# A change to a kernel

A Trainium2 kernel in Tile for eight cores. Each change is traced through the code before it is run; then its result is given, and at the end why.

## The inputs

From the reference program:

~~~python
D_MODEL = 1024
BATCH = 1
SEQ = 256
DEPTH = 2
HEAD_DIM = 64
RET_HEADS = 4
RET_DIM = RET_HEADS * HEAD_DIM
SSD_HEADS = 8
SSD_HEAD_DIM = 64
SSD_INNER = SSD_HEADS * SSD_HEAD_DIM
SSD_GROUPS = 2
SSD_STATE = 64
SSD_CONV = 4
SSD_CONV_DIM = SSD_INNER + 2 * SSD_GROUPS * SSD_STATE
SB_HEADS = 4
SB_DIM = SB_HEADS * HEAD_DIM
D_MIX = RET_DIM + SSD_INNER + SB_DIM
IN_SPLITS = (RET_DIM, RET_DIM, RET_DIM, RET_DIM, SSD_INNER, SSD_CONV_DIM, SSD_HEADS, SB_DIM, SB_DIM, SB_DIM)
D_IN = 4 * RET_DIM + SSD_INNER + SSD_CONV_DIM + SSD_HEADS + 3 * SB_DIM
CHUNK = 128
Q_BLOCK = 128
D_FF = 3584
N_EXPERTS = 8
TOP_K = 2
ROPE_BASE = 10000.0
EPS = 1e-6
N_DENSE = (DEPTH + 1) // 2
N_MOE = DEPTH // 2
kernel_name = 'hybrid_retention_ssd_stickbreaking_moe'
_drawn_inputs = setup_float32
def setup_float32(seed: int = 0) -> dict:
    key = jax.random.key(0)
    ks = jax.random.split(key, 20)
    f32 = jnp.float32
    nrm = lambda k, shape, fan: jax.random.normal(k, shape, f32) * (fan ** -0.5)
    gain = lambda k, shape: 1.0 + 0.02 * jax.random.normal(k, shape, f32)
    dt = jnp.exp(jax.random.uniform(ks[6], (DEPTH, SSD_HEADS), f32) * (math.log(0.1) - math.log(0.001)) + math.log(0.001))
    return {
        'x': jax.random.normal(ks[0], (BATCH, SEQ, D_MODEL), f32),
        'norm1_w': gain(ks[1], (DEPTH, D_MODEL)),
        'w_in': nrm(ks[2], (DEPTH, D_MODEL, D_IN), D_MODEL),
        'ret_norm_w': gain(ks[3], (DEPTH, RET_DIM)),
        'ssd_conv_w': nrm(ks[4], (DEPTH, SSD_CONV, SSD_CONV_DIM), SSD_CONV),
        'ssd_conv_b': 0.01 * jax.random.normal(ks[5], (DEPTH, SSD_CONV_DIM), f32),
        'ssd_dt_bias': dt + jnp.log(-jnp.expm1(-dt)),
        'ssd_a_log': jnp.log(jax.random.uniform(ks[7], (DEPTH, SSD_HEADS), f32, 1.0, 16.0)),
        'ssd_d': gain(ks[8], (DEPTH, SSD_HEADS)),
        'ssd_norm_w': gain(ks[9], (DEPTH, SSD_INNER)),
        'w_out': nrm(ks[10], (DEPTH, D_MIX, D_MODEL), D_MIX),
        'norm2_w': gain(ks[11], (DEPTH, D_MODEL)),
        'ffn_w_gate': nrm(ks[12], (N_DENSE, D_MODEL, D_FF), D_MODEL),
        'ffn_w_up': nrm(ks[13], (N_DENSE, D_MODEL, D_FF), D_MODEL),
        'ffn_w_down': nrm(ks[14], (N_DENSE, D_FF, D_MODEL), D_FF),
        'moe_router': nrm(ks[15], (N_MOE, D_MODEL, N_EXPERTS), D_MODEL),
        'moe_w_gate': nrm(ks[16], (N_MOE, N_EXPERTS, D_MODEL, D_FF), D_MODEL),
        'moe_w_up': nrm(ks[17], (N_MOE, N_EXPERTS, D_MODEL, D_FF), D_MODEL),
        'moe_w_down': nrm(ks[18], (N_MOE, N_EXPERTS, D_FF, D_MODEL), D_FF),
        'final_norm_w': gain(ks[19], (D_MODEL,)),
    }
def setup_float32(seed=0):
    import zlib
    import numpy as np
    out = dict(_drawn_inputs(seed))
    spreads = {}
    factors = {'ret_norm_w': 3.046, 'ssd_conv_b': 3.13, 'ssd_d': 3.156, 'final_norm_w': 2.837}
    for name, (base, spread) in spreads.items():
        noise = np.random.default_rng([zlib.crc32(name.encode()), seed]).standard_normal(out[name].shape)
        drawn = base * np.exp(spread * noise) if base else spread * noise
        out[name] = jnp.asarray(drawn.astype(out[name].dtype))
    for name, factor in factors.items():
        out[name] = (out[name] * factor).astype(out[name].dtype)
    return out
def setup_inputs():
    return {k: jnp.asarray(v).astype(jnp.bfloat16) for k, v in setup_float32(0).items()}
~~~

## The kernel

This version passes the check below. Parts that the changes do not touch are left out, as marked.

~~~python
import ml_dtypes
import numpy as np
import concourse.bass as bass
from concourse import mybir
AF = mybir.ActivationFunctionType
OP = mybir.AluOpType
AX = mybir.AxisListType
BF = mybir.dt.bfloat16
F32 = mybir.dt.float32
I32 = mybir.dt.int32
EIGHT = ("core_a", "core_b", "hbm")
EPS = 1e-6
NEG = -1e30
CAP = 128
NBUF = 14
EXPLN = "natural_log_exp_and_others"
SILU = "silu_and_others"
def input_shard_spec():
    return {
        "norm2_w": (None, EIGHT),
        "ret_norm_w": (None, ("core_a", "core_b")),
        "ssd_dt_bias": (None, EIGHT),
# ... lines 23 to 60 left out
def kernel(tc, ins, outs):
# ... lines 62 to 71 left out
    with tc.sbuf_pool(name="cst", bufs=1) as cst, tc.sbuf_pool(name="wbig", bufs=1) as wb, \
            tc.sbuf_pool(name="wk", bufs=1) as wk, tc.psum_pool(name="ps", bufs=1) as pp:
        TAGS = {"A": 4, "B": 2, "C": 1, "W": 1}
        cyc = [0]
        def ps(cols=512, dt=F32, tag=None):
            if tag is None:
                tag = "AAAABBC"[cyc[0] % 7]
                cyc[0] += 1
            return pp.tile([128, cols], dt, name="ps" + tag, tag=tag, bufs=TAGS[tag])
        def wt(shape, dt, name, tag=None, bufs=1):
            return wk.tile(shape, dt, name=name, tag=tag or name, bufs=bufs)
        def cs(shape, dt, name, tag=None):
            return cst.tile(shape, dt, name=name, tag=tag or name, bufs=1)
        def PRE(name):
            tc.keep_in_program_order(nc.scalar.preload_act_table_set(name))
# ... lines 87 to 96 left out
        WD = [[], []]
        trig = cs([128, 256], F32, "trig")
        half_ = 2312 * blk + 64 * hq
        def load_win(l):
            src = w_in[l].rearrange("(k p) e -> p k e", p=128)
            wa = wb.tile([128, 2, 8, 256], BF, name=f"wa_{l}", tag="wbuf", bufs=NBUF)
            wc = wb.tile([128, 4096], BF, name=f"wc_{l}", tag="wbuf", bufs=NBUF)
# ... lines 104 to 106 left out
            rec = WD[l].append
            def ld(dst, src_):
                rec(e.dma_start(out=dst, in_=src_))
            ld(wv[:, :, 64:65], src[:, :, bass.ds(2304 + pid, 1)])
# ... lines 111 to 134 left out
        CV = ((64, 23, 64 * pid), (0, 23, 640 + 64 * grp), (0, 13, 512 + 64 * grp))
        for (c0, r0, off) in CV:
            nc.gpsimd.dma_start(out=st_[r0 + 8:r0 + 10, c0:c0 + 64], in_=cvb[:, bass.ds(off, 64)])
        W = [load_win(0)]
        ident = cs([128, 128], F32, "ident")
        identb, iotab = idb[:, 0:128], idb[:, 128:256]
        ownb, lgam, dbias, kscale, rneg, vmean = pct[:, 0:8], pct[:, 8:9], pct[:, 9:10], pct[:, 10:11], pct[:, 11:12], pct[:, 13:14]
# ... lines 142 to 153 left out
        WOD = [[], []]
        def load_wout(l):
            wo = cs([128, 8, 128], BF, f"wo_{l}")
            s = ins["w_out"][l]
            WOD[l].append(nc.sync.dma_start(out=wo[64:128, :, :], in_=s[256:768, :].rearrange("(r p) d -> p r d", p=64)))
            WOD[l].append(nc.sync.dma_start(out=wo[0:64, 0:4, :], in_=s[0:256, :].rearrange("(r p) d -> p r d", p=64)))
            WOD[l].append(nc.sync.dma_start(out=wo[0:64, 4:8, :], in_=s[768:1024, :].rearrange("(r p) d -> p r d", p=64)))
            return wo
        def load_gu(tag, src, cols):
            t = wb.tile([128, 8, 512], BF, name=tag, tag="wbuf", bufs=NBUF)
            s = src.rearrange("(k p) f -> p k f", p=128)
            for q in range(4):
                PF.append(nc.sync.dma_start(out=t[:, 2 * q:2 * q + 2, 0:cols], in_=s[:, 2 * q:2 * q + 2, 0:cols]))
            return t
        def load_dn(src, rows):
            t = wb.tile([128, 4, 1024], BF, name="wd", tag="wbuf", bufs=NBUF)
            nf = rows // 128
            for q in range(nf):
                PF.append(nc.sync.dma_start(out=t[:, q, :], in_=src[q * 128:(q + 1) * 128, :]))
            if rows % 128:
                PF.append(nc.sync.dma_start(out=t[0:rows % 128, nf, :], in_=src[nf * 128:rows, :]))
            return t
# ... lines 176 to 180 left out
        WO = [load_wout(0)]
        PF = []
        FG = load_gu("wg", ins["ffn_w_gate"][0], 448)
        nc.sync.dma_start(out=FG[:, :, 448:512], in_=ins["ffn_w_up"][0].rearrange("(k p) f -> p k f", p=128)[:, :, 384:448])
        FU = load_gu("wu", ins["ffn_w_up"][0], 384)
        FD0 = len(PF)
        FD = load_dn(ins["ffn_w_down"][0], 448)
        FD1 = len(PF)
        WO.append(load_wout(1))
        MG, MU, MD = [], [], []
# ... lines 191 to 203 left out
        SYNC = mybir.DependencyInfo(mybir.DependencyClass.Sync, mybir.DependencyReason.DATA)
        nxt = [FD1 + 2]
        def gate(dmas, ins_):
            for d in dmas:
                tc.add_manual_dep(d.ins, ins_.ins.name, SYNC, reason="load window")
        def window(n, ins_):
            gate(PF[nxt[0]:nxt[0] + n], ins_)
            nxt[0] += n
# ... lines 212 to 214 left out
        def warm(n):
            for _ in range(n):
                i = nc.tensor.matmul(pw[:, 0:512], lhsT=identb, rhs=wmt[:], start=True, stop=True)
                tc.keep_in_program_order(i)
        def pow_rstd(out, in_):
            nc.scalar.activation(out, in_, AF.Ln, bias=epsb[0:out.shape[0], :])
            nc.scalar.activation(out, out, AF.Exp, scale=-0.5)
        def halves(x, n, tag):
            h = wt([128, 2, n], BF, tag)
            nc.vector.tensor_copy(h[:, 0, :], x)
            nc.vector.tensor_tensor(out=h[:, 1, :], in0=x, in1=h[:, 0, :], op=OP.subtract)
            return h
        def spread(p, h, col, c0):
            for q in range(2):
                nc.tensor.matmul(p[:, c0:c0 + 128], lhsT=h[:, q, col:col + 1].to_broadcast([128, 128]), rhs=identb, start=(q == 0), stop=(q == 1))
        def bcast(h, tag, ptag=None):
            p = ps(tag=ptag)
            for i in range(2):
                spread(p, h, i, i * 128)
            sb = wt([128, 256], F32, tag)
            nc.scalar.copy(sb[:], p[:, 0:256])
            return sb
# ... lines 237 to 243 left out
        def exchange(out_t, in_t, a2a=False):
            kw = {"rearrange": "R p S f -> S p R f"} if a2a else {"repeat": "R p f -> S p R f"}
            xn_[0] += 1
            with tc.collective(replica_groups=G8, shared_outs=[out_t], sems=1, stream=f"x{xn_[0]}") as cc:
                (r,) = cc.sems
                inc = cc.remote_dma_broadcast_einops(out_t, in_t, remote_sem=r, **kw)
                cc.wait_inc(r, inc, acquire=[out_t])
        def stats(gat, c0, n):
            v = gat[:, :, c0:c0 + 4].bitcast(F32)
            ss = wt([128, 2], F32, f"ss{n}")
            nc.vector.tensor_reduce(out=ss[:], in_=v.rearrange("p r b -> p b r"), op=OP.add, axis=AX.X)
            rs = wt([128, 2], F32, f"rs{n}")
            pow_rstd(rs[:], ss[:])
            return rs
        def ssq_pay(sq, scale_col, lo, hi, dst, ptag=None):
            p = ps(tag=ptag)
            for b in range(2):
                nc.tensor.matmul(p[:, b:b + 1], lhsT=sq[lo:hi, b * 128:(b + 1) * 128], rhs=scale_col[lo:hi, :], start=True, stop=True)
            return nc.vector.tensor_copy(dst, p[:, 0:2])
# ... lines 263 to 269 left out
        with tc.manual_schedule(engines={mybir.EngineType.PE, mybir.EngineType.DVE, mybir.EngineType.Activation}):
# ... lines 271 to 292 left out
        iota = cs([128, 128], F32, "iota")
# ... lines 294 to 304 left out
        ee = cs([128, 512], F32, "ee")
        def cmp(e, out, op, mul=1.0):
            e.tensor_scalar(out=out, in0=iota[:], scalar1=pidx[:, 0:1], scalar2=mul, op0=op, op1=OP.mult)
        nc.vector.tensor_copy(pidx[:], idb[:, 256:257])
# ... lines 309 to 326 left out
        def decay():
            nc.scalar.activation(dec[:, 0:128], far[:, 0:128], AF.Exp, scale=lgam, bias=dbias2[:, 0:1])
            nc.scalar.activation(dec[:, 128:256], far[:, 128:256], AF.Exp, scale=lgam, bias=dbias)
            nc.gpsimd.tensor_copy(dec[:, 256:384], dec[:, 0:128])
            cmp(nc.gpsimd, striub[:], OP.is_gt)
# ... lines 332 to 339 left out
        def conv_rows():
            pprm = ps(1024, BF, tag="B")
            nc.tensor.transpose(pprm[:, 0:64], st_[:, :], identb[0:64, 0:64])
            nc.vector.tensor_copy(prm[:], pprm[:, 0:64])
        def conv_diag1(k):
            nc.vector.tensor_scalar(out=dg1[0][:, k, :], in0=identb[0:64, 0:64], scalar1=prm[0:64, 13 + k:14 + k], scalar2=None, op0=OP.mult)
        def conv_diag():
            for k in range(4):
                nc.scalar.mul(dg2[0][:, k, :], identb, prm[:, 23 + k:24 + k])
        def conv_rest():
            nc.vector.tensor_scalar(out=dgd[0][64:128, :], in0=identb[64:128, 64:128], scalar1=sc[64:128, 2, 0:1], scalar2=None, op0=OP.mult)
            nc.vector.tensor_scalar(out=ncb1[:, 0, :], in0=prm[:, 21:23], scalar1=-1.0, scalar2=None, op0=OP.mult)
            nc.vector.tensor_scalar(out=ncb1[:, 1, :], in0=prm[:, 31:33], scalar1=-1.0, scalar2=None, op0=OP.mult)
        def own_x():
            for b in range(2):
                nc.tensor.matmul(pw[:, 128 + b * 128:256 + b * 128], lhsT=xtok[:, b, bass.ds(128 * pid, 128)], rhs=identb, start=True, stop=True)
            return nc.scalar.copy, (xres[:], pw[:, 128:384])
        def late_params():
            nc.tensor.matmul(pw[:, 0:5], lhsT=stl[0:5, :], rhs=identb[0:5, 0:5], start=True, stop=True)
        def mixer(l, xT, rs, xres):
            w1, wqk, wv = W[l]
            V, A, T, G = nc.vector, nc.scalar, nc.tensor, nc.gpsimd
            mm = dict(skip_group_check=True)
            def proj(wt_, c0, m=128, tag=None):
                p = ps(tag=tag)
                for k in range(8):
                    T.matmul(p[0:m, 0:256], lhsT=wt_[:, k, c0:c0 + m], rhs=xT[:, k, 0:256], start=(k == 0), stop=(k == 7))
                return p
# ... lines 368 to 402 left out
            def scores(p, start):
                T.matmul(p[:, 0:256], lhsT=kk[:, 0:128], rhs=qa[:], start=start, stop=True, **mm)
                T.matmul(p[:, 256:384], lhsT=kk[:, 128:256], rhs=qa[:, 128:256], start=False, stop=True, **mm)
            def weigh(p, v, w, lo=0, first=True):
                T.matmul(p[lo:lo + 64, 0:256], lhsT=v[:, 0, :], rhs=w[:, 0:256], start=first, stop=False, **mm)
                T.matmul(p[lo:lo + 64, 128:256], lhsT=v[:, 1, :], rhs=w[:, 256:384], start=False, stop=True, **mm)
            def fill(n):
                for _ in range(n):
                    T.matmul(pw[:, 128:512], lhsT=identb, rhs=wmt[:, 0:384], start=True, stop=True)
            with tc.manual_schedule(engines={mybir.EngineType.PE, mybir.EngineType.DVE, mybir.EngineType.Activation}):
# ... lines 413 to 449 left out
                pa = ps(tag="B")
# ... lines 451 to 466 left out
                pc2 = ps(tag="B")
# ... lines 468 to 482 left out
                pk = ps(tag="A")
# ... lines 484 to 494 left out
                px = ps(1024, BF, tag="B")
                for b in range(2):
                    T.transpose(px[:, b * 64:(b + 1) * 64], cx[64:128, b * 128:(b + 1) * 128], identb[64:128, 64:128])
                pcb = ps(tag="B")
                T.matmul(pcb[:, 0:256], lhsT=bs[:, 0:128], rhs=cx[0:64, :], start=True, stop=True)
# ... lines 500 to 504 left out
                A.activation(ez[:], ez[:], AF.Ln, bias=1.0)
                V.tensor_tensor(out=zp[:], in0=pz[:, 0:384], in1=sbm[:], op=OP.add)
                V.tensor_tensor(out=st[:], in0=pz[:, 0:384], in1=dec[:], op=OP.mult)
                A.activation(zm[:], zp[:], AF.Abs)
                A.activation(zm[:], zm[:], AF.Exp, scale=-1.0)
                A.activation(zm[:], zm[:], AF.Ln, bias=1.0)
                A.activation(ez[:], ez[:], AF.Exp, scale=-1.0)
                V.tensor_tensor(out=xdt[:], in0=px[:, 0:128].rearrange("p (b c) -> p b c", b=2), in1=dt_[:].rearrange("p (b o) -> p b o", o=1).to_broadcast([128, 2, 64]), op=OP.mult)
                V.tensor_tensor(out=mt[:], in0=pcb[:, 0:384], in1=lt[:], op=OP.mult)
                V.scalar_tensor_tensor(out=sp[:], in0=zp[:], scalar=0.0, in1=zm[:], op0=OP.max, op1=OP.add)
                V.tensor_tensor(out=ez[:], in0=ez[:], in1=zr[:], op=OP.mult)
                if l == 0:
                    V.tensor_copy(prl[:], pw[:, 0:5])
                T.matmul(pz[:, 0:384], lhsT=identb, rhs=sbm[:], start=False, stop=True, **mm)
                pr = ps(tag="A")
                weigh(pr, vc, st)
                A.activation(sqr[:], pr[0:64, 0:256], AF.Square)
                py = ps(tag="A")
                T.matmul(py[64:128, 0:256], lhsT=dgd[l][64:128, :], rhs=cx[64:128, :], start=True, stop=False, **mm)
                weigh(py, xdt, mt, 64, False)
                pvr = ps(tag="A")
# ... lines 526 to 536 left out
                V.tensor_tensor(out=gr[:], in0=gr[:], in1=rr[:], op=OP.mult)
                po = ps(tag="B")
                weigh(po, bv, ww)
                if l == 0:
                    cp, args = own_x()
                    cp(*args)
                ssq_pay(sqs, s256, 64, 128, pay[:, 256:260].bitcast(F32), "B")
                rin = V.tensor_tensor(out=pay[0:64, 0:256], in0=gr[:], in1=po[0:64, 0:256], op=OP.add)
            if l == 0:
                for d in rare:
                    gate([d], rin)
            warm(7)
            window(6 if l == 0 else 8, rin)
            mg32 = wt([128, 8, 130], F32, f"mg{l}", "E1" if l else "E0")
            exchange(mg32[:], pay32[:])
            mg = mg32[:].bitcast(BF)
            sv = mg[:, :, 256:260].bitcast(F32)
            gs = wt([128, 4], F32, "gs")
            wo = WO[l]
            t0 = wt([128, 256], F32, "t0")
            t1 = wt([128, 256], F32, "t1")
            xn = wt([128, 256], F32, f"xmix{l}")
            with tc.manual_schedule(engines={mybir.EngineType.PE, mybir.EngineType.DVE, mybir.EngineType.Activation}):
                pp2, p0, p1, gb = ps(tag="A"), ps(tag="A"), ps(tag="A"), ps(tag="A")
                T.matmul(pp2[:, 0:256], lhsT=ident[:], rhs=xres[:], start=True, stop=False)
                for g in range(2):
                    V.tensor_reduce(out=gs[:, 2 * g:2 * g + 2], in_=sv[:, 4 * g:4 * g + 4, :].rearrange("p r b -> p b r"), op=OP.add, axis=AX.X)
                pow_rstd(gs[:], gs[:])
                for r in range(4):
# ... lines 566 to 571 left out
                for b in range(2):
                    for g in range(2):
                        spread(gb, gh, 2 * g + b, (2 * b + g) * 128)
                A.copy(t0[:], p0[:, 0:256])
                A.copy(t1[:], p1[:, 0:256])
                cb = [slice(b * 128, (b + 1) * 128) for b in range(2)]
                for b in range(2):
                    V.tensor_tensor(out=t0[:, cb[b]], in0=t0[:, cb[b]], in1=gb[:, b * 256:b * 256 + 128], op=OP.mult)
                    V.tensor_tensor(out=t1[:, cb[b]], in0=t1[:, cb[b]], in1=gb[:, b * 256 + 128:b * 256 + 256], op=OP.mult)
                for b in range(2):
                    V.tensor_tensor(out=t0[:, cb[b]], in0=t0[:, cb[b]], in1=t1[:, cb[b]], op=OP.add)
                for b in range(2):
                    V.tensor_tensor(out=xn[:, cb[b]], in0=pp2[:, cb[b]], in1=t0[:, cb[b]], op=OP.add)
            return xn
        sent = []
        def send_x(x, wcol, n):
            pay32 = wt([128, 130], F32, f"payx{n}")
            pay = pay32[:].bitcast(BF)
            sq = wt([128, 256], BF, "sqx")
            for b in range(2):
                nc.scalar.activation(sq[:, b * 128:(b + 1) * 128], x[:, b * 128:(b + 1) * 128], AF.Square)
            nc.vector.tensor_scalar(out=pay[:, 0:256], in0=x[:], scalar1=wcol, scalar2=None, op0=OP.mult)
            rin = ssq_pay(sq, s1024, 0, 128, pay[:, 256:260].bitcast(F32))
            sent.append(rin)
            if n == 1:
                gate(WOD[1], rin)
                gate(WD[1], rin)
                window(7, rin)
            else:
                window(20, rin)
            warm(9 if n == 1 else 6)
            g32 = wt([128, 8, 130], F32, f"gx{n}", "E0" if n == 2 else "E1")
            exchange(g32[:], pay32[:])
            return g32[:].bitcast(BF)
        x1 = mixer(0, xT0, rs0, xres)
        h1 = send_x(x1, n2o[:, 0:1], 1)
        late = [nc.gpsimd.tensor_scalar(out=dg2[1][:, k, :], in0=identb, scalar1=prm[:, 27 + k:28 + k], scalar2=None, op0=OP.mult) for k in range(4)]
        late += [nc.gpsimd.tensor_scalar(out=dg1[1][:, k, :], in0=identb[0:64, 0:64], scalar1=prm[0:64, 17 + k:18 + k], scalar2=None, op0=OP.mult) for k in range(4)]
        late.append(nc.gpsimd.tensor_scalar(out=dgd[1][64:128, :], in0=identb[64:128, 64:128], scalar1=sc[64:128, 2, 1:2], scalar2=None, op0=OP.mult))
        late.append(nc.gpsimd.tensor_scalar(out=rtr[:], in0=rt_b[:], scalar1=n2o[:, 1:2], scalar2=None, op0=OP.mult))
        for i in late:
            gate([i], sent[0])
        act = wt([128, 4, 256], BF, "act0", "J2")
        rb1 = wt([128, 256], F32, "rb")
        with tc.manual_schedule(engines={mybir.EngineType.PE, mybir.EngineType.DVE, mybir.EngineType.Activation}):
            pd = [ps(tag="A") for _ in range(4)]
            rs1 = stats(h1, 256, 1)
            rh1 = halves(rs1[:], 2, "rh1")
            nc.scalar.preload_act_table_set(SILU)
            def ffn_up(j, tag):
                m = 128 if j < 3 else 64
                pgu = ps(tag=tag)
                for k in range(8):
                    nc.tensor.matmul(pgu[:, 0:256], lhsT=FG[:, k, j * 128:(j + 1) * 128], rhs=h1[:, k, 0:256], start=(k == 0), stop=(k == 7))
                if j == 3:
                    pb = ps(tag="B")
                    for i in range(2):
                        spread(pb, rh1, i, i * 128)
                    nc.vector.tensor_copy(rb1[:], pb[:, 0:256])
                else:
                    for k in range(8):
                        nc.tensor.matmul(pgu[:, 256:512], lhsT=FU[:, k, j * 128:(j + 1) * 128], rhs=h1[:, k, 0:256], start=(k == 0), stop=(k == 7))
                fa = wt([128, 256], F32, "fa", bufs=2)
                nc.vector.tensor_tensor(out=fa[0:m], in0=pgu[0:m, 0:256], in1=rb1[0:m], op=OP.mult)
                nc.scalar.activation(fa[0:m], fa[0:m], AF.Silu)
                up = pgu[:, 256:512] if j < 3 else pgu[64:128, 0:256]
                nc.vector.tensor_tensor(out=act[0:m, j, :], in0=up, in1=fa[0:m], op=OP.mult)
            def ffn_down(j):
                m = 128 if j < 3 else 64
                for d in range(8):
                    nc.tensor.matmul(pd[d // 2][:, (d % 2) * 256:(d % 2) * 256 + 256], lhsT=FD[0:m, j, d * 128:(d + 1) * 128], rhs=act[0:m, j, :],
                                     start=(j == 3 and d % 2 == 0), stop=(j == 2), skip_group_check=True)
            ffn_up(3, "B")
            ffn_up(0, "C")
# ... lines 646 to 648 left out
            for j in range(3):
                ffn_down(j)
        fpay = wt([128, 8, 256], BF, "fpay", "P1")
        for q in range(4):
            dst = fpay[:, 2 * q:2 * q + 2, :]
            src = pd[q][:, :].rearrange("p (a t) -> p a t", a=2)
            if q % 2:
                rin = nc.vector.tensor_copy(dst, src)
            else:
                nc.scalar.copy(dst, src)
        window(4, rin)
        warm(8)
        frec = wt([128, 8, 256], BF, "frec", "E2")
        exchange(frec[:], fpay[:], a2a=True)
        PRE(EXPLN)
        pf = ps()
        for b in range(2):
            for r in range(8):
                nc.tensor.matmul(pf[:, b * 128:(b + 1) * 128], lhsT=identb, rhs=frec[:, r, b * 128:(b + 1) * 128], start=(r == 0), stop=(r == 7))
        x2 = wt([128, 256], F32, "x2")
        for c_ in (slice(0, 128), slice(128, 256)):
            nc.vector.tensor_tensor(out=x2[:, c_], in0=pf[:, c_], in1=rb1[:, c_], op=OP.mult)
        for c_ in (slice(0, 128), slice(128, 256)):
            nc.vector.tensor_tensor(out=x2[:, c_], in0=x2[:, c_], in1=x1[:, c_], op=OP.add)
        h2 = send_x(x2, n1o, 2)
        rs2 = stats(h2, 256, 2)
        x3 = mixer(1, h2, rs2, x2)
        sq = wt([128, 256], BF, "sqx")
        for b in range(2):
            nc.scalar.activation(sq[:, b * 128:(b + 1) * 128], x3[:, b * 128:(b + 1) * 128], AF.Square)
        mpay32 = wt([128, 146], F32, "mpay")
        mpay = mpay32[:].bitcast(BF)
        pt = ps()
        for b in range(2):
            nc.tensor.transpose(pt[:, b * 128:(b + 1) * 128], x3[:, b * 128:(b + 1) * 128], ident[:])
        pl = ps()
# ... lines 685 to 688 left out
        nc.vector.tensor_tensor(out=mpay[:, 0:256].rearrange("p (b d) -> p b d", b=2), in0=pt[:, 0:256].rearrange("p (b d) -> p b d", b=2),
                                in1=n2row[:].rearrange("p (o d) -> p o d", o=1).to_broadcast([128, 2, 128]), op=OP.mult)
        rin = nc.scalar.copy(mpay[:, 256:292].bitcast(F32), pl[:, 0:18])
        window(len(PF), rin)
        x3t = wt([128, 256], F32, "x3t")
        nc.scalar.copy(x3t[:], pt[:, 0:256])
        yT = [ps(tag="A"), ps(tag="A")]
        pg = [ps(tag="A"), ps(tag="A")]
        pu = [ps(tag="B"), ps(tag="B")]
        for t in pg + pu + yT:
            tc.keep_in_program_order(nc.tensor.matmul(t[:], lhsT=identb, rhs=wmt[:], start=True, stop=True))
        warm(7)
        mgx32 = wt([128, 8, 146], F32, "mgx", "E2")
        exchange(mgx32[:], mpay32[:])
        mgx = mgx32[:].bitcast(BF)
        V, A, T, G = nc.vector, nc.scalar, nc.tensor, nc.gpsimd
        st18 = wt([128, 18], F32, "st18")
        lgr = st18[:, 2:18].rearrange("p (b e) -> p b e", b=2)
        pro = wt([128, 2, 8], F32, "pro")
        le = wt([128, 2], F32, "le")
        top = wt([128, 2, 8], F32, "top")
        msko = wt([128, 2], BF, "msko")
        mskb = wt([128, 2, 8], BF, "mskb")
        posb = wt([128, 2, 8], BF, "posb")
        poso = wt([128, 2], F32, "poso")
        oh = wt([128, 2, CAP], BF, "oh")
        cnt = wt([128, 1], I32, "cnt")
        cmx = wt([128, 1], I32, "cmx")
        rs3 = wt([128, 2], F32, "rs3")
        hn = wt([128, 2, 8, 128], BF, "hn", "P1")
        hg = wt([128, 8, CAP], BF, "hg")
        ge = wt([128, 2], F32, "ge")
        g2_ = wt([128, 2], F32, "g2_")
        geh = wt([128, 2, 2], BF, "geh")
        gslot = wt([128, 1], F32, "gslot")
        with tc.manual_schedule(engines={mybir.EngineType.PE, mybir.EngineType.DVE, mybir.EngineType.Activation}):
            pq = ps(tag="C")
            V.tensor_reduce(out=st18[:], in_=mgx[:, :, 256:292].bitcast(F32).rearrange("p r c -> p c r"), op=OP.add, axis=AX.X)
            pow_rstd(rs3[:], st18[:, 0:2])
            for b in range(2):
                V.max(out=top[:, b, :], in_=lgr[:, b, :])
            V.tensor_tensor(out=pro[:], in0=lgr, in1=ownb.rearrange("p (o e) -> p o e", o=1).to_broadcast([128, 2, 8]), op=OP.mult)
            V.tensor_reduce(out=le[:], in_=pro[:], op=OP.add, axis=AX.X)
            V.tensor_tensor(out=msko[:], in0=le[:], in1=top[:, :, 1], op=OP.is_ge)
            A.mul(hn[:, 0, 0:6], mgx[:, 0:6, 0:128], rs3[:, 0:1])
            G.tensor_scalar(out=hn[:, 0, 6:8], in0=mgx[:, 6:8, 0:128], scalar1=rs3[:, 0:1], scalar2=None, op0=OP.mult)
            T.matmul(pq[:, 0:1], lhsT=striub[:], rhs=msko[:, 0:1], start=True, stop=True)
            T.matmul(pq[:, 1:2], lhsT=striub[:], rhs=msko[:, 1:2], start=True, stop=False)
            T.matmul(pq[:, 1:2], lhsT=onesb[:], rhs=msko[:, 0:1], start=False, stop=True)
            T.matmul(pq[:, 2:3], lhsT=onesb[:], rhs=msko[:, 0:1], start=True, stop=False)
            T.matmul(pq[:, 2:3], lhsT=onesb[:], rhs=msko[:, 1:2], start=False, stop=True)
            V.tensor_tensor(out=mskb[:], in0=lgr, in1=top[:, :, 1:2].to_broadcast([128, 2, 8]), op=OP.is_ge)
            V.scalar_tensor_tensor(out=poso[:], in0=pq[:, 0:2], scalar=1.0, in1=msko[:], op0=OP.add, op1=OP.mult)
            V.tensor_scalar(out=cnt[:], in0=pq[:, 2:3], scalar1=float(CAP), scalar2=32.0, op0=OP.min, op1=OP.max)
            for b in range(2):
                V.tensor_scalar(out=oh[:, b, :], in0=iota[:], scalar1=poso[:, b:b + 1], scalar2=None, op0=OP.is_equal)
            V.tensor_scalar(out=hn[:, 1], in0=mgx[:, :, 128:256], scalar1=rs3[:, 1:2], scalar2=None, op0=OP.mult)
            T.matmul(pq[:, 16:24], lhsT=striub[:], rhs=mskb[:, 0, :], start=True, stop=True)
            T.matmul(pq[:, 24:32], lhsT=striub[:], rhs=mskb[:, 1, :], start=True, stop=False)
            T.matmul(pq[:, 24:32], lhsT=onesb[:], rhs=mskb[:, 0, :], start=False, stop=True)
            T.matmul(pq[:, 32:40], lhsT=onesb[:], rhs=mskb[:, 0, :], start=True, stop=False)
            T.matmul(pq[:, 32:40], lhsT=onesb[:], rhs=mskb[:, 1, :], start=False, stop=True)
            nreg = nc.values_load(cnt[0:1, 0:1], engines=[mybir.EngineType.PE], min_val=32, max_val=CAP)
            sr = nc.tensor.shape_register(0)
            nc.tensor.move_shape([sr], [[(1, nreg)]])
            for q in range(2):
                for b in range(2):
                    for k in range(4 * q, 4 * q + 4):
                        T.matmul(pg[q][:, (k % 4) * CAP:(k % 4 + 1) * CAP], lhsT=hn[:, b, k, :], rhs=oh[:, b, :], start=(b == 0 and k % 4 == 0), stop=(b == 1),
                                 skip_group_check=True)
                for z in range(2):
                    a = 4 * q + 2 * z
                    dst = hg[:, a:a + 2, :]
                    src = pg[q][:, 2 * z * CAP:(2 * z + 2) * CAP].rearrange("p (k s) -> p k s", k=2)
                    if z:
                        A.copy(dst, src)
                    else:
                        V.tensor_copy(dst, src)
            V.scalar_tensor_tensor(out=posb[:], in0=pq[:, 16:32].rearrange("p (b e) -> p b e", b=2), scalar=1.0, in1=mskb[:], op0=OP.add, op1=OP.mult)
            V.tensor_reduce(out=cmx[:], in_=pq[:, 32:40], op=OP.max, axis=AX.X)
            V.tensor_tensor(out=g2_[:], in0=top[:, :, 1], in1=top[:, :, 0], op=OP.subtract)
            V.tensor_tensor(out=le[:], in0=le[:], in1=top[:, :, 0], op=OP.subtract)
            V.tensor_tensor(out=le[:], in0=le[:], in1=rs3[:], op=OP.mult)
            V.tensor_tensor(out=g2_[:], in0=g2_[:], in1=rs3[:], op=OP.mult)
            A.activation(ge[:], le[:], AF.Exp)
            A.activation(g2_[:], g2_[:], AF.Exp)
            A.preload_act_table_set(SILU)
            V.tensor_scalar(out=g2_[:], in0=g2_[:], scalar1=1.0, scalar2=None, op0=OP.add)
            V.reciprocal(g2_[:], g2_[:])
            V.tensor_tensor(out=ge[:], in0=ge[:], in1=g2_[:], op=OP.mult)
            V.tensor_copy(geh[:, 0, :], ge[:])
            V.tensor_tensor(out=geh[:, 1, :], in0=ge[:], in1=geh[:, 0, :], op=OP.subtract)
        S = wt([128, 8, 256], BF, "S")
        def gate_up(c):
            for (pt_, wt_) in ((pg[c % 2], MG[c]), (pu[c % 2], MU[c])):
                for j in range(4):
                    for k in range(8):
                        nc.tensor.matmul(pt_[:, j * CAP:(j + 1) * CAP].shape_from_register(sr), lhsT=wt_[:, k, j * 128:(j + 1) * 128],
                                         rhs=hg[:, k, :].shape_from_register(sr), start=(k == 0), stop=(k == 7))
            ma = wt([128, 512], F32, "ma", bufs=2)
            am = wt([128, 4, CAP], BF, "am", bufs=3)
            nc.scalar.activation(ma[:], pg[c % 2][:], AF.Silu)
            nc.vector.tensor_tensor(out=am[:].rearrange("p j s -> p (j s)"), in0=pu[c % 2][:], in1=ma[:], op=OP.mult)
            return am
        def down(c, am):
            jd = [(j, d) for j in range(4) for d in range(8)] if c < 6 else [(j, d) for d in range(8) for j in range(4)]
            for j, d in jd:
                    nc.tensor.matmul(yT[d // 4][:, (d % 4) * CAP:(d % 4 + 1) * CAP].shape_from_register(sr), lhsT=MD[c][:, j, d * 128:(d + 1) * 128],
                                     rhs=am[:, j, :].shape_from_register(sr), start=(c == 0 and j == 0 and d % 4 == 0), stop=(c == 6 and j == 3), skip_group_check=True)
        def build_s(q):
            p = ps(tag="C")
            for e in range(2):
                for b in range(2):
                    nc.tensor.matmul(p[:, (2 * e + b) * 128:(2 * e + b + 1) * 128], lhsT=posb[:, b, 2 * q + e:2 * q + e + 1].to_broadcast([128, 128]),
                                     rhs=identb, start=True, stop=True)
            nc.vector.tensor_scalar(out=S[:, 2 * q:2 * q + 2, :].rearrange("p e t -> p (e t)"), in0=p[:], scalar1=pidx[:, 0:1], scalar2=None, op0=OP.is_equal)
        def second_pass():
            pos2 = wt([128, 2], F32, "pos2")
            nc.vector.tensor_scalar(out=pos2[:], in0=poso[:], scalar1=-float(CAP), scalar2=None, op0=OP.add)
            oh2 = wt([128, 2, CAP], BF, "oh")
            for b in range(2):
                nc.vector.tensor_scalar(out=oh2[:, b, :], in0=iota[:], scalar1=pos2[:, b:b + 1], scalar2=None, op0=OP.is_equal)
            hg2 = wt([128, 8, CAP], BF, "hg")
            for k in range(8):
                p = ps(tag="C")
                for b in range(2):
                    nc.tensor.matmul(p[:, 0:CAP], lhsT=hn[:, b, k, :], rhs=oh2[:, b, :], start=(b == 0), stop=(b == 1))
                nc.vector.tensor_copy(hg2[:, k, :], p[:, 0:CAP])
            p = ps(tag="C")
            for b in range(2):
                for q in range(2):
                    nc.tensor.matmul(p[:, 0:1], lhsT=oh2[:, b, :], rhs=geh[:, q, b:b + 1], start=(b == 0 and q == 0), stop=(b == 1 and q == 1))
            gsl2 = wt([128, 1], F32, "gslot")
            nc.vector.tensor_copy(gsl2[:], p[:, 0:1])
            PRE(SILU)
            yac = wt([128, 8 * CAP], F32, "yac", "E2")
            nc.vector.memset(yac[:], 0.0)
            with tc.For_i(0, 3584, 512) as f0:
                wg = wb.tile([128, 8, 512], BF, name="wg", tag="wbuf", bufs=NBUF)
                wu = wb.tile([128, 8, 512], BF, name="wu", tag="wbuf", bufs=NBUF)
                wd = wb.tile([128, 4, 1024], BF, name="wd", tag="wbuf", bufs=NBUF)
                for t_, nm in ((wg, "moe_w_gate"), (wu, "moe_w_up")):
                    nc.sync.dma_start(out=t_[:], in_=ins[nm][0, 0].rearrange("(k p) f -> p k f", p=128)[:, :, bass.ds(f0, 512)])
                nc.sync.dma_start(out=wd[:], in_=ins["moe_w_down"][0, 0][bass.ds(f0, 512), :].rearrange("(f p) d -> p f d", p=128))
                pg2, pu2 = ps(tag="B"), ps(tag="B")
                for pt_, wt_ in ((pg2, wg), (pu2, wu)):
                    for j in range(4):
                        for k in range(8):
                            nc.tensor.matmul(pt_[:, j * CAP:(j + 1) * CAP], lhsT=wt_[:, k, j * 128:(j + 1) * 128], rhs=hg2[:, k, :],
                                             start=(k == 0), stop=(k == 7))
                ma = wt([128, 512], F32, "ma", bufs=2)
                am = wt([128, 4, CAP], BF, "am", bufs=3)
                nc.scalar.activation(ma[:], pg2[:], AF.Silu)
                nc.vector.tensor_tensor(out=am[:].rearrange("p j s -> p (j s)"), in0=pu2[:], in1=ma[:], op=OP.mult)
                y2 = [ps(tag="A"), ps(tag="A")]
                for d in range(8):
                    for j in range(4):
                        nc.tensor.matmul(y2[d // 4][:, (d % 4) * CAP:(d % 4 + 1) * CAP], lhsT=wd[:, j, d * 128:(d + 1) * 128], rhs=am[:, j, :],
                                         start=(j == 0), stop=(j == 3))
                for hf in range(2):
                    v = yac[:, hf * 512:(hf + 1) * 512]
                    nc.vector.tensor_tensor(out=v, in0=v, in1=y2[hf][:], op=OP.add)
            yTs2 = wt([128, 8, CAP], BF, "yTs", "J2")
            ypay2 = wt([128, 8, 128], BF, "ypay", "gb")
            for hf in range(2):
                nc.vector.tensor_copy(yTs2[:, 4 * hf:4 * hf + 4, :], yac[:, hf * 512:(hf + 1) * 512].rearrange("p (d s) -> p d s", d=4))
                p = ps(1024, BF, tag="B")
                for d in range(4):
                    nc.tensor.transpose(p[:, d * 128:(d + 1) * 128], yTs2[:, 4 * hf + d, :], identb)
                nc.vector.tensor_scalar(out=ypay2[:, 4 * hf:4 * hf + 4, :], in0=p[:, 0:512].rearrange("p (d s) -> p d s", d=4),
                                        scalar1=gsl2[:, 0:1], scalar2=None, op0=OP.mult)
            S2_ = wt([128, 8, 256], BF, "S2_", "E0")
            pid2 = wt([128, 1], F32, "pid2")
            nc.vector.tensor_scalar(out=pid2[:], in0=pidx[:], scalar1=float(CAP), scalar2=None, op0=OP.add)
            for q in range(4):
                p = ps(tag="C")
                for e in range(2):
                    for b in range(2):
                        nc.tensor.matmul(p[:, (2 * e + b) * 128:(2 * e + b + 1) * 128], lhsT=posb[:, b, 2 * q + e:2 * q + e + 1].to_broadcast([128, 128]),
                                         rhs=identb, start=True, stop=True)
                nc.vector.tensor_scalar(out=S2_[:, 2 * q:2 * q + 2, :].rearrange("p e t -> p (e t)"), in0=p[:], scalar1=pid2[:, 0:1], scalar2=None, op0=OP.is_equal)
            yrec2 = wt([128, 8, 128], BF, "yrec2", "gw2")
            exchange(yrec2[:], ypay2[:], a2a=True)
            p = ps(tag="C")
            for b in range(2):
                for e in range(8):
                    nc.tensor.matmul(p[:, b * 128:(b + 1) * 128], lhsT=S2_[:, e, b * 128:(b + 1) * 128], rhs=yrec2[:, e, :], start=(e == 0), stop=(e == 7))
            xm = nc.scalar.copy(x3t[:], p[:, 0:256])
            gate([nc.scalar.preload_act_table_set(EXPLN)], xm)
            nc.vector.tensor_tensor(out=x4[:], in0=x4[:], in1=x3t[:], op=OP.add)
        prev = None
        for c in range(7):
            am = gate_up(c)
            if c == 0:
                pgs = ps(tag="C")
                for b in range(2):
                    for q in range(2):
                        nc.tensor.matmul(pgs[:, 0:1], lhsT=oh[:, b, :], rhs=geh[:, q, b:b + 1], start=(b == 0 and q == 0), stop=(b == 1 and q == 1))
                nc.vector.tensor_copy(gslot[:], pgs[:, 0:1])
            if c < 2:
                build_s(c)
            if prev is not None:
                down(c - 1, prev)
            prev = am
        down(6, prev)
        yTs = wt([128, 8, CAP], BF, "yTs", "J2")
        ypay = wt([128, 8, 128], BF, "ypay", "gb")
        nc.vector.tensor_copy(yTs[:, 0:4, :], yT[0][:].rearrange("p (d s) -> p d s", d=4))
        nc.scalar.copy(yTs[:, 4:8, :], yT[1][:].rearrange("p (d s) -> p d s", d=4))
        for hf in range(2):
            p = ps(1024, BF)
            for d in range(4):
                nc.tensor.transpose(p[:, d * 128:(d + 1) * 128], yTs[:, 4 * hf + d, :], identb)
            dst = ypay[:, 4 * hf:4 * hf + 4, :]
            src = p[:, 0:512].rearrange("p (d s) -> p d s", d=4)
            if hf:
                ym = nc.scalar.mul(dst, src, gslot[:, 0:1])
            else:
                nc.vector.tensor_scalar(out=dst, in0=src, scalar1=gslot[:, 0:1], scalar2=None, op0=OP.mult)
        for q in range(2, 4):
            build_s(q)
        warm(4)
        yrec = wt([128, 8, 128], BF, "yrec")
        exchange(yrec[:], ypay[:], a2a=True)
        many = nc.values_load(cmx[0:1, 0:1], min_val=0, max_val=256)
        x4 = wt([128, 256], F32, "x4", "t0")
        epay32 = wt([128, 130], F32, "epay")
        epay = epay32[:].bitcast(BF)
        ms4 = wt([128, 2], F32, "ms4")
        junk2 = wt([128, 128], BF, "junk2")
        pre = nc.scalar.preload_act_table_set(EXPLN)
        gate([pre], ym)
        pf2 = ps()
        for b in range(2):
            for e in range(8):
                nc.tensor.matmul(pf2[:, b * 128:(b + 1) * 128], lhsT=S[:, e, b * 128:(b + 1) * 128], rhs=yrec[:, e, :], start=(e == 0), stop=(e == 7))
        nc.vector.tensor_tensor(out=x4[:], in0=pf2[:, 0:256], in1=x3t[:], op=OP.add)
        def send_y():
            for b in range(2):
                nc.scalar.activation(junk2[:], x4[:, b * 128:(b + 1) * 128], AF.Square, scale=1.0 / 32, accum_out=ms4[:, b:b + 1])
                nc.vector.tensor_tensor(out=epay[:, b * 128:(b + 1) * 128], in0=x4[:, b * 128:(b + 1) * 128], in1=fnw[:], op=OP.mult)
            nc.vector.tensor_copy(epay[:, 256:260].bitcast(F32), ms4[:])
            exchange(eg32[:], epay32[:])
        eg32 = wt([128, 8, 130], F32, "eg", "E1")
        send_y()
        with tc.If(many > CAP):
            second_pass()
            send_y()
        eg = eg32[:].bitcast(BF)
        rs4 = stats(eg, 256, 4)
        yo = wt([128, 2, 8, 128], BF, "yo", "P1")
        for b in range(2):
            src = eg[:, :, b * 128:(b + 1) * 128]
            nc.scalar.mul(yo[:, b, 6:8], src[:, 6:8], rs4[:, b:b + 1])
            nc.vector.tensor_scalar(out=yo[:, b, 0:6], in0=src[:, 0:6], scalar1=rs4[:, b:b + 1], scalar2=None, op0=OP.mult)
            nc.sync.dma_start(out=outs[0][0, b * 128:(b + 1) * 128, :], in_=yo[:, b].rearrange("p r d -> p (r d)"))
~~~

## The check

Each version is built for the chip and then run in the instruction-level simulator with its race detector on. The run must end, and the outputs must be finite and agree with the reference within bounds. A version can fail by a data race, a semaphore race, a deadlock, NaN or inf, wrong values, a read of memory that it has not written, or a refusal by the build. The simulator fills memory that was never written with NaN and refuses most reads of bytes that still belong to an earlier tile. Tile gives a tile its slot at its first write; tiles of one tag take their slots in the order in which the code first writes them, while other ready work may be reordered; a deadlock over slots is found when the kernel is built. The race detector takes semaphore waits and drains, with what follows from them, as order. Queue order serves between TensorE's matmuls and transposes, except in the row-tile case below; on another engine it does not order a compute instruction's write after an earlier compute instruction's read, whatever the distance. It also counts as data races, when nothing orders them, two engines on one PSUM bank and 32-partition quadrant, reads included; two matmuls from different row tiles of one tiling mode into one bank and quadrant; and two Pool instructions in which different Q7 cores both read or both write the same 16 partitions, the cores being counted from each operand's start partition. A wait on an engine's compute instruction covers its earlier compute instructions. Most reads of SBUF or PSUM bytes last written under another tensor's name are refused, padding included.

## Change 1, to the kernel above

~~~diff
--- before.py
+++ after.py
@@ -546,7 +546,7 @@
                 for d in rare:
                     gate([d], rin)
             warm(7)
-            window(6 if l == 0 else 8, rin)
+            window(6 if l == 0 else 7, rin)
             mg32 = wt([128, 8, 130], F32, f"mg{l}", "E1" if l else "E0")
             exchange(mg32[:], pay32[:])
             mg = mg32[:].bitcast(BF)
@@ -661,15 +661,15 @@
         frec = wt([128, 8, 256], BF, "frec", "E2")
         exchange(frec[:], fpay[:], a2a=True)
         PRE(EXPLN)
-        pf = ps()
-        for b in range(2):
-            for r in range(8):
-                nc.tensor.matmul(pf[:, b * 128:(b + 1) * 128], lhsT=identb, rhs=frec[:, r, b * 128:(b + 1) * 128], start=(r == 0), stop=(r == 7))
         x2 = wt([128, 256], F32, "x2")
-        for c_ in (slice(0, 128), slice(128, 256)):
-            nc.vector.tensor_tensor(out=x2[:, c_], in0=pf[:, c_], in1=rb1[:, c_], op=OP.mult)
-        for c_ in (slice(0, 128), slice(128, 256)):
-            nc.vector.tensor_tensor(out=x2[:, c_], in0=x2[:, c_], in1=x1[:, c_], op=OP.add)
+        with tc.manual_schedule(engines={mybir.EngineType.PE, mybir.EngineType.DVE}):
+            pf = [ps(tag="A"), ps(tag="A")]
+            for b in range(2):
+                c_ = slice(b * 128, (b + 1) * 128)
+                for r in range(8):
+                    nc.tensor.matmul(pf[b][:, 0:128], lhsT=identb, rhs=frec[:, r, c_], start=(r == 0), stop=(r == 7))
+                nc.vector.tensor_tensor(out=x2[:, c_], in0=pf[b][:, 0:128], in1=rb1[:, c_], op=OP.mult)
+                nc.vector.tensor_tensor(out=x2[:, c_], in0=x2[:, c_], in1=x1[:, c_], op=OP.add)
         h2 = send_x(x2, n1o, 2)
         rs2 = stats(h2, 256, 2)
         x3 = mixer(1, h2, rs2, x2)
@@ -712,10 +712,10 @@
         posb = wt([128, 2, 8], BF, "posb")
         poso = wt([128, 2], F32, "poso")
         oh = wt([128, 2, CAP], BF, "oh")
+        ohu = wt([128, 2, CAP], BF, "ohu")
         cnt = wt([128, 1], I32, "cnt")
         cmx = wt([128, 1], I32, "cmx")
         rs3 = wt([128, 2], F32, "rs3")
-        hn = wt([128, 2, 8, 128], BF, "hn", "P1")
         hg = wt([128, 8, CAP], BF, "hg")
         ge = wt([128, 2], F32, "ge")
         g2_ = wt([128, 2], F32, "g2_")
@@ -725,13 +725,11 @@
             pq = ps(tag="C")
             V.tensor_reduce(out=st18[:], in_=mgx[:, :, 256:292].bitcast(F32).rearrange("p r c -> p c r"), op=OP.add, axis=AX.X)
             pow_rstd(rs3[:], st18[:, 0:2])
+            V.tensor_tensor(out=pro[:], in0=lgr, in1=ownb.rearrange("p (o e) -> p o e", o=1).to_broadcast([128, 2, 8]), op=OP.mult)
             for b in range(2):
                 V.max(out=top[:, b, :], in_=lgr[:, b, :])
-            V.tensor_tensor(out=pro[:], in0=lgr, in1=ownb.rearrange("p (o e) -> p o e", o=1).to_broadcast([128, 2, 8]), op=OP.mult)
             V.tensor_reduce(out=le[:], in_=pro[:], op=OP.add, axis=AX.X)
             V.tensor_tensor(out=msko[:], in0=le[:], in1=top[:, :, 1], op=OP.is_ge)
-            A.mul(hn[:, 0, 0:6], mgx[:, 0:6, 0:128], rs3[:, 0:1])
-            G.tensor_scalar(out=hn[:, 0, 6:8], in0=mgx[:, 6:8, 0:128], scalar1=rs3[:, 0:1], scalar2=None, op0=OP.mult)
             T.matmul(pq[:, 0:1], lhsT=striub[:], rhs=msko[:, 0:1], start=True, stop=True)
             T.matmul(pq[:, 1:2], lhsT=striub[:], rhs=msko[:, 1:2], start=True, stop=False)
             T.matmul(pq[:, 1:2], lhsT=onesb[:], rhs=msko[:, 0:1], start=False, stop=True)
@@ -741,8 +739,9 @@
             V.scalar_tensor_tensor(out=poso[:], in0=pq[:, 0:2], scalar=1.0, in1=msko[:], op0=OP.add, op1=OP.mult)
             V.tensor_scalar(out=cnt[:], in0=pq[:, 2:3], scalar1=float(CAP), scalar2=32.0, op0=OP.min, op1=OP.max)
             for b in range(2):
-                V.tensor_scalar(out=oh[:, b, :], in0=iota[:], scalar1=poso[:, b:b + 1], scalar2=None, op0=OP.is_equal)
-            V.tensor_scalar(out=hn[:, 1], in0=mgx[:, :, 128:256], scalar1=rs3[:, 1:2], scalar2=None, op0=OP.mult)
+                V.tensor_scalar(out=oh[:, b, :], in0=iota[:], scalar1=poso[:, b:b + 1], scalar2=rs3[:, b:b + 1], op0=OP.is_equal, op1=OP.mult)
+            for b in range(2):
+                G.tensor_scalar(out=ohu[:, b, :], in0=iota[:], scalar1=poso[:, b:b + 1], scalar2=None, op0=OP.is_equal)
             T.matmul(pq[:, 16:24], lhsT=striub[:], rhs=mskb[:, 0, :], start=True, stop=True)
             T.matmul(pq[:, 24:32], lhsT=striub[:], rhs=mskb[:, 1, :], start=True, stop=False)
             T.matmul(pq[:, 24:32], lhsT=onesb[:], rhs=mskb[:, 0, :], start=False, stop=True)
@@ -754,7 +753,8 @@
             for q in range(2):
                 for b in range(2):
                     for k in range(4 * q, 4 * q + 4):
-                        T.matmul(pg[q][:, (k % 4) * CAP:(k % 4 + 1) * CAP], lhsT=hn[:, b, k, :], rhs=oh[:, b, :], start=(b == 0 and k % 4 == 0), stop=(b == 1),
+                        T.matmul(pg[q][:, (k % 4) * CAP:(k % 4 + 1) * CAP].shape_from_register(sr), lhsT=mgx[:, k, b * 128:(b + 1) * 128],
+                                 rhs=oh[:, b, :].shape_from_register(sr), start=(b == 0 and k % 4 == 0), stop=(b == 1),
                                  skip_group_check=True)
                 for z in range(2):
                     a = 4 * q + 2 * z
@@ -806,22 +806,24 @@
             pos2 = wt([128, 2], F32, "pos2")
             nc.vector.tensor_scalar(out=pos2[:], in0=poso[:], scalar1=-float(CAP), scalar2=None, op0=OP.add)
             oh2 = wt([128, 2, CAP], BF, "oh")
-            for b in range(2):
-                nc.vector.tensor_scalar(out=oh2[:, b, :], in0=iota[:], scalar1=pos2[:, b:b + 1], scalar2=None, op0=OP.is_equal)
+            ohu2 = wt([128, 2, CAP], BF, "ohu")
+            for b in range(2):
+                nc.vector.tensor_scalar(out=ohu2[:, b, :], in0=iota[:], scalar1=pos2[:, b:b + 1], scalar2=None, op0=OP.is_equal)
+                nc.vector.tensor_scalar(out=oh2[:, b, :], in0=ohu2[:, b, :], scalar1=rs3[:, b:b + 1], scalar2=None, op0=OP.mult)
             hg2 = wt([128, 8, CAP], BF, "hg")
             for k in range(8):
                 p = ps(tag="C")
                 for b in range(2):
-                    nc.tensor.matmul(p[:, 0:CAP], lhsT=hn[:, b, k, :], rhs=oh2[:, b, :], start=(b == 0), stop=(b == 1))
+                    nc.tensor.matmul(p[:, 0:CAP], lhsT=mgx[:, k, b * 128:(b + 1) * 128], rhs=oh2[:, b, :], start=(b == 0), stop=(b == 1))
                 nc.vector.tensor_copy(hg2[:, k, :], p[:, 0:CAP])
             p = ps(tag="C")
             for b in range(2):
                 for q in range(2):
-                    nc.tensor.matmul(p[:, 0:1], lhsT=oh2[:, b, :], rhs=geh[:, q, b:b + 1], start=(b == 0 and q == 0), stop=(b == 1 and q == 1))
+                    nc.tensor.matmul(p[:, 0:1], lhsT=ohu2[:, b, :], rhs=geh[:, q, b:b + 1], start=(b == 0 and q == 0), stop=(b == 1 and q == 1))
             gsl2 = wt([128, 1], F32, "gslot")
             nc.vector.tensor_copy(gsl2[:], p[:, 0:1])
             PRE(SILU)
-            yac = wt([128, 8 * CAP], F32, "yac", "E2")
+            yac = wt([128, 8 * CAP], F32, "yac", "P1")
             nc.vector.memset(yac[:], 0.0)
             with tc.For_i(0, 3584, 512) as f0:
                 wg = wb.tile([128, 8, 512], BF, name="wg", tag="wbuf", bufs=NBUF)
@@ -883,7 +885,7 @@
                 pgs = ps(tag="C")
                 for b in range(2):
                     for q in range(2):
-                        nc.tensor.matmul(pgs[:, 0:1], lhsT=oh[:, b, :], rhs=geh[:, q, b:b + 1], start=(b == 0 and q == 0), stop=(b == 1 and q == 1))
+                        nc.tensor.matmul(pgs[:, 0:1], lhsT=ohu[:, b, :], rhs=geh[:, q, b:b + 1], start=(b == 0 and q == 0), stop=(b == 1 and q == 1))
                 nc.vector.tensor_copy(gslot[:], pgs[:, 0:1])
             if c < 2:
                 build_s(c)
@@ -893,18 +895,23 @@
         down(6, prev)
         yTs = wt([128, 8, CAP], BF, "yTs", "J2")
         ypay = wt([128, 8, 128], BF, "ypay", "gb")
-        nc.vector.tensor_copy(yTs[:, 0:4, :], yT[0][:].rearrange("p (d s) -> p d s", d=4))
-        nc.scalar.copy(yTs[:, 4:8, :], yT[1][:].rearrange("p (d s) -> p d s", d=4))
-        for hf in range(2):
-            p = ps(1024, BF)
-            for d in range(4):
-                nc.tensor.transpose(p[:, d * 128:(d + 1) * 128], yTs[:, 4 * hf + d, :], identb)
-            dst = ypay[:, 4 * hf:4 * hf + 4, :]
-            src = p[:, 0:512].rearrange("p (d s) -> p d s", d=4)
-            if hf:
-                ym = nc.scalar.mul(dst, src, gslot[:, 0:1])
-            else:
-                nc.vector.tensor_scalar(out=dst, in0=src, scalar1=gslot[:, 0:1], scalar2=None, op0=OP.mult)
+        with tc.manual_schedule(engines={mybir.EngineType.PE, mybir.EngineType.DVE, mybir.EngineType.Activation}):
+            for q in range(4):
+                src = yT[q // 2][:, (q % 2) * 256:(q % 2) * 256 + 256].rearrange("p (d s) -> p d s", d=2)
+                if q % 2:
+                    nc.scalar.copy(yTs[:, 2 * q:2 * q + 2, :], src)
+                else:
+                    nc.vector.tensor_copy(yTs[:, 2 * q:2 * q + 2, :], src)
+            for q in range(4):
+                p = ps(1024, BF, tag="B" if q % 2 else "A")
+                for d in range(2):
+                    nc.tensor.transpose(p[:, d * 128:(d + 1) * 128], yTs[:, 2 * q + d, :], identb)
+                dst = ypay[:, 2 * q:2 * q + 2, :]
+                src = p[:, 0:256].rearrange("p (d s) -> p d s", d=2)
+                if q % 2 == 0:
+                    ym = nc.scalar.mul(dst, src, gslot[:, 0:1])
+                else:
+                    nc.vector.tensor_scalar(out=dst, in0=src, scalar1=gslot[:, 0:1], scalar2=None, op0=OP.mult)
         for q in range(2, 4):
             build_s(q)
         warm(4)
@@ -918,11 +925,12 @@
         junk2 = wt([128, 128], BF, "junk2")
         pre = nc.scalar.preload_act_table_set(EXPLN)
         gate([pre], ym)
-        pf2 = ps()
+        pf2 = [ps(tag="A"), ps(tag="A")]
         for b in range(2):
+            c_ = slice(b * 128, (b + 1) * 128)
             for e in range(8):
-                nc.tensor.matmul(pf2[:, b * 128:(b + 1) * 128], lhsT=S[:, e, b * 128:(b + 1) * 128], rhs=yrec[:, e, :], start=(e == 0), stop=(e == 7))
-        nc.vector.tensor_tensor(out=x4[:], in0=pf2[:, 0:256], in1=x3t[:], op=OP.add)
+                nc.tensor.matmul(pf2[b][:, 0:128], lhsT=S[:, e, c_], rhs=yrec[:, e, :], start=(e == 0), stop=(e == 7))
+            nc.vector.tensor_tensor(out=x4[:, c_], in0=pf2[b][:, 0:128], in1=x3t[:, c_], op=OP.add)
         def send_y():
             for b in range(2):
                 nc.scalar.activation(junk2[:], x4[:, b * 128:(b + 1) * 128], AF.Square, scale=1.0 / 32, accum_out=ms4[:, b:b + 1])
~~~

### Trace

1. The hunks, in order.
 - a: `window(... else 7, rin)`: one load fewer is gated in mixer 1.
 - b: `pf` becomes two "A" tiles inside a manual schedule for PE and DVE; one untagged `ps()` call goes.
 - c: new tile `ohu`, 2*128*2 = 512 B; `hn` (tag P1) goes.
 - d: `pro` moves before `V.max`; both `hn` scalings on ACT and Pool go.
 - e: `oh` carries `rs3`; `ohu` is built on Pool; the DVE `hn` scaling goes.
 - f: gather matmuls read `mgx` and `oh`, with `shape_from_register(sr)` on output and moving operand.
 - g: `second_pass` uses `ohu2`, `oh2`, `mgx`; `yac` moves from E2 to P1.
 - h: `pgs` reads `ohu`.
 - i: the tail copies run in quarters, transposes go to tags A/B, under a manual schedule.
 - j: `pf2` becomes two "A" tiles.

2. Hunk a. The windows run 6, 7, 4, 20, then 8 becoming 7, then `window(len(PF), rin)`. Is a load left ungated? The last slice takes everything from `nxt[0]` on, so the displaced load is gated on the `mpay` copy. It is one of the weight loads consumed in `gate_up`/`down`, after that copy, so nothing before the copy needs it. No cycle is formed by the printed lines.

3. Hunk b. For b=0, eight matmuls write `pf[0][:, 0:128]`, r=0 with start, r=7 with stop; DVE multiplies by `rb1` and adds `x1`. For b=1, PE writes `pf[1]`, another bank, while DVE may read `pf[0]`. The four A slots were held by `pd`, whose last readers are the `fpay` copies. `frec` depends on the exchange of `fpay`, so those slots can be free. `rb1` was written in `ffn_up(3)`. The in-place add on `x2` follows the multiply, with a dependency Tile tracks. Both halves of `x2` are written before `send_x`.

4. The untagged-cycle shift. Dropping one `ps()` moves the later tags of `pt` and `pl` by one place in "AAAABBC". Can that starve the one C slot? `pt` is read by the `mpay` multiply and the `x3t` copy, `pl` by `rin`. All these precede the first use of `pq`, and none depends on `pq`. Whatever tag either gets, no circular wait follows.

5. Hunk d. `pro` needs `lgr` and `ownb`, not `top`. `le` follows `pro`, `msko` follows both. The swap changes no value.

6. Hunk e. `V.tensor_scalar(... scalar1=poso, scalar2=rs3, is_equal, mult)` has two [128,1] scalars, both F32; the Trainium skill's Vector page asks that two pointer scalars share a dtype, which holds. `rs3` is written whole by `pow_rstd`. `ohu` on Pool reads `iota` and `poso`, both SBUF, so no PSUM operand reaches that engine. Both Pool instructions span all 128 partitions from 0, so core k keeps the same 16 partitions. `poso` is ordered to Pool by a tracked dependency.

7. Numerics. Before, bf16(x·rs) was gathered by 1.0. Now x in bf16 is multiplied by bf16(rs), then rounded to `hg`. A per-token scale error up to about 2^-9 replaces a rounding of the same size per element. Router logits and gates still use F32 `rs3`. The gate sum uses unscaled `ohu`, so `gslot` is not multiplied by `rs3`. Values stay close.

8. Hunk f, order. `values_load`, `shape_register` and `move_shape` stand before the `for q` loop, so `sr` is set before its first use. `cnt` is produced by DVE ahead of every later DVE wait on `pg`. PE waits on `cnt`, which needs only `pq[:, 2:3]`; no cycle.

9. Hunk f, columns. Take nreg = 60: each 128-column slot of `pg[0]` gets columns 0..59. b=0,k=0 has start and clears the bank's bits; k=1..3 find clear bits and overwrite; b=1 adds. k=4 starts `pg[1]` the same way. Is column 60 ever unwritten when the copies read the full width? `tc.keep_in_program_order(nc.tensor.matmul(t[:], ...))` for `pg + pu + yT` wrote all 512 columns under the same tiles. As the Trainium skill's PSUM page says, start clears bits, not data, so those bytes remain readable.

10. Where the junk goes. `hg` columns 60..127 hold `wmt` products, but `gate_up` reads `hg` with `sr`. The Silu reads full `pg`, so `ma` and `am` have junk there; `down` reads `am` with `sr`. `yT` columns past nreg keep their own warm products and reach `yTs`. After transposing, rows past the count are scaled by `gslot`, which is 0 there because no `ohu` column matches. `wmt`'s fill is in omitted lines, yet the same products already travelled through `yT` and times 0 in the base version. Counts below 32 are also covered, since slots between count and 32 gather zeros.

11. The operand `lhsT=mgx[:, k, b * 128:(b + 1) * 128]` is a bf16 view of `mgx32`, row of 292, written by the collective with acquire. Columns 0..255 are payload, so 128-wide slices are in bounds.

12. Hunk g. `mgx` now lives into the `If`. With `yac` left in E2 that would conflict; it is in P1, 4096 B, like `fpay` and `yo`. `fpay`'s last reader is its exchange. `yo` (P1) comes after the `If`, and is fully written (blocks 0:6 and 6:8 for both b) before its store. Could `yo` overwrite `yac`? `yo` needs `eg`, whose resend in the branch follows the last `yac` read through `ypay2`; the branch is one scheduled unit. `ohu2` and `oh2` are written whole before their matmuls.

13. Hunk i. q=0 on DVE and q=1 on ACT read halves of the same bank `yT[0]`. Is that a collision? They belong to one tensor, and Tile serializes a same-bank pair of engines within a tensor, reads included. q=2,3 likewise on `yT[1]`.

14. Slots in i. A holds `pg[0]`, `pg[1]`, `yT[0]`, `yT[1]`; the `pg` readers finished with chunk 6, so the q=0 and q=2 tiles have slots; B frees from `pu`. Transposes fill 256 columns, and the reads cover `p[:, 0:256]`. ACT takes q=0,2 and DVE q=1,3 on separate tiles. All eight rows of `yTs` and `ypay` are written. `ym` is q=2, the last ACT use, so the EXPLN load still follows it.

15. Hunk j. Two A slots free from the finished transposes or `yT`. Each half of `x4` is written from its own bank before `send_y`; `x3t` is complete.

16. Growth is 512 B with `hn` sharing an unchanged P1 slot. The riskiest access is the full-width read of partly rewritten `pg`, closed by the full-width warm matmuls on `pg + pu + yT`; next is the DVE/ACT pair on `yT`, closed by same-bank tracking. The forecast is that the check is met.

Verdict before the run: it passes the check (chance of passing: 87 in 100).

### Result

The version passed the check.

## Why change 1 passed

A near version deadlocked:

~~~text
concourse.bass_interp.DeadlockException: Deadlock detected!
Tile yac_2258 (needed by I-2259, InstMemset from kernel.py::827) is waiting for a slot of tag 'E2' of pool 'wk' (bufs=1); all of that tag's slots are held by mgx_1292.
If the tiles on a line above must be live at the same time, raise bufs= for their tag or give some of them another tag.
Core 0, ins I-2260, BassTileLoopBlock from kernel.py::828 deadlocked waiting for instruction I-2259, InstMemset from kernel.py::827 to complete in instruction I-2260
Core 0, ins I-2386, InstTensorCopy from kernel.py::856 deadlocked waiting for instruction I-2382, InstTensorTensor from kernel.py::852 to complete in instruction I-2386
[cut]
~~~

From that version to this one:

~~~diff
--- before.py
+++ after.py
@@ -824,5 +824,5 @@
             nc.vector.tensor_copy(gsl2[:], p[:, 0:1])
             PRE(SILU)
-            yac = wt([128, 8 * CAP], F32, "yac", "E2")
+            yac = wt([128, 8 * CAP], F32, "yac", "P1")
             nc.vector.memset(yac[:], 0.0)
             with tc.For_i(0, 3584, 512) as f0:
~~~

The tightest place is slot reuse inside `second_pass`. The base version read `hn` (tag P1) there, and `mgx` (E2) had its last reader before `tc.If(many > CAP)`, so `yac` could take E2. The change deletes `hn` and makes the branch read `lhsT=mgx[:, k, b * 128:(b + 1) * 128]`, so `mgx` is now used inside the arm.

The near version differs only in leaving `yac` on "E2". Its message: `yac_2258`, needed by the memset, waits for a slot of 'E2' (bufs=1), and "all of that tag's slots are held by mgx_1292". The memset stands after the `mgx` matmuls in the code, so reader order alone does not explain the hold. Likely the release of a tile made outside the If comes only after the whole block, since an If is scheduled as one unit. `yac` would then wait for a release behind its own block.

With "P1" the previous holder in the printed lines is `fpay`, whose last reader, its exchange, stands before the If. The next holder, `yo`, is first written after it. Each takes 4096 B per partition: 8·128·4, 8·256·2 and 2·8·128·2.

The deciding rule, from the message: a tag with bufs=1 cannot serve a new tile in the branch while an outer tile read there still holds its slot.

On a chip. No chip run of this version is shown, and a pass in the simulator leaves that open.

The trace in hindsight. Step 12 decided it: "With `yac` left in E2 that would conflict". The near version's run confirms the conflict, with `mgx_1292` as holder. The step gives the longer life of `mgx` as the reason, but not why an earlier reader in the same arm fails to free the slot; that remains likely only. Step 7 is false in part: the gathered values are still rounded to bf16 in `hg`, so the scale error of bf16(rs) is added to the per-element rounding and does not replace it, and its bound is about 2^-8, not 2^-9. Step 10 rested on the left-out fill of `wmt`, and step 2 on left-out loads in the windows. The pass settles, for the simulator, the partly rewritten `pg` banks of steps 9 and 10, the accuracy question of step 7, the shared `yT` banks of step 13 and the shifted tags of step 4. Step 16 ranks the `pg` read as riskiest; no run of a near version bears on that.

To carry over. When a change makes a conditional block read a tile allocated before it, check every tile first written inside that block under the same tag: with bufs=1 the outer tile may hold the slot although its last reader stands earlier in the block.
